# A change to a kernel

A Trainium2 kernel in raw Bass. Each change is traced through the code before it is run; then its result is given, and at the end why.

## The inputs

From the reference program:

~~~python
D_MODEL = 1024
BATCH = 1
SEQ = 256
DEPTH = 1
N_HEADS = 8
HEAD_DIM = 64
ATTN_WIDTH = N_HEADS * HEAD_DIM
ATTN_SCALE = HEAD_DIM ** -0.5
IDX_HEADS = 8
IDX_DIM = 64
IDX_SCALE = (IDX_HEADS ** -0.5) * (IDX_DIM ** -0.5)
TOPK_MAX = 256
Q_BLOCK = 128
CONV_CH = 512
CONV_WIDTH = 31
N_BRANCH = 2
N_BUCKETS = 32
MAX_DISTANCE = 128
N_EXPERTS = 32
TOP_K_EXPERTS = 4
D_EXPERT = 1024
SWIGLU_LIMIT = 7.0
SWIGLU_ALPHA = 1.702
PLE_DIM = 256
LN_EPS = 1e-5
DEEPNORM_ALPHA = (2 * DEPTH) ** 0.25
DEEPNORM_BETA = (8 * DEPTH) ** -0.25
IN_SPLITS = [ATTN_WIDTH, ATTN_WIDTH, ATTN_WIDTH, IDX_HEADS * IDX_DIM, IDX_DIM, IDX_HEADS,
             2 * CONV_CH, D_MODEL, D_MODEL]
IN_COLS = sum(IN_SPLITS)
kernel_name = "hybrid_dsa_conformer_moe_block"
_drawn_inputs = setup_inputs
def setup_inputs(seed: int = 0) -> dict:
    key = jax.random.key(seed)
    ks = jax.random.split(key, 26)
    f32 = jnp.float32
    def nrm(k, shape, fan_in, scale=1.0):
        return jax.random.normal(k, shape, f32) * (scale * fan_in ** -0.5)
    def small(k, shape, s=0.02):
        return jax.random.normal(k, shape, f32) * s
    L = DEPTH
    return {
        "x": jax.random.normal(ks[0], (BATCH, SEQ, D_MODEL), f32),
        "p": jax.random.normal(ks[1], (DEPTH, BATCH, SEQ, PLE_DIM), f32),
        "w_in": nrm(ks[2], (L, D_MODEL, IN_COLS), D_MODEL),
        "b_in": small(ks[3], (L, IN_COLS)),
        "w_o_attn": nrm(ks[4], (L, ATTN_WIDTH, D_MODEL), ATTN_WIDTH),
        "w_dw": nrm(ks[5], (L, CONV_WIDTH, CONV_CH), CONV_WIDTH),
        "b_dw": small(ks[6], (L, CONV_CH)),
        "conv_ln_g": 1.0 + small(ks[7], (L, CONV_CH)),
        "conv_ln_b": small(ks[8], (L, CONV_CH)),
        "w_o_conv": nrm(ks[9], (L, CONV_CH, D_MODEL), CONV_CH),
        "w_out": nrm(ks[10], (L, D_MODEL, D_MODEL), D_MODEL, DEEPNORM_BETA),
        "ln1_g": 1.0 + small(ks[11], (L, D_MODEL)),
        "ln1_b": small(ks[12], (L, D_MODEL)),
        "w_router": nrm(ks[13], (L, D_MODEL, N_EXPERTS), D_MODEL),
        "b_router": small(ks[14], (L, N_EXPERTS), 0.01),
        "w_gate_up": nrm(ks[15], (L, N_EXPERTS, D_MODEL, 2 * D_EXPERT), D_MODEL),
        "b_gate_up": small(ks[16], (L, N_EXPERTS, 2 * D_EXPERT)),
        "w_down": nrm(ks[17], (L, N_EXPERTS, D_EXPERT, D_MODEL), D_EXPERT, DEEPNORM_BETA),
        "b_down": small(ks[18], (L, N_EXPERTS, D_MODEL)),
        "w_ple_gate": nrm(ks[19], (L, D_MODEL, D_MODEL), D_MODEL),
        "w_ple_proj": nrm(ks[20], (L, PLE_DIM, D_MODEL), PLE_DIM, DEEPNORM_BETA),
        "ln2_g": 1.0 + small(ks[21], (L, D_MODEL)),
        "ln2_b": small(ks[22], (L, D_MODEL)),
        "rel_bias": small(ks[23], (N_BUCKETS, N_HEADS), 0.5),
    }
def setup_inputs(seed=0):
    import zlib
    import numpy as np
    out = dict(_drawn_inputs(seed))
    spreads = {}
    factors = {'b_dw': 3.281,
     'conv_ln_g': 4.217,
     'conv_ln_b': 4.547,
     'b_router': 3.382,
     'b_gate_up': 8.0,
     'b_down': 6.627,
     'ln2_g': 2.748,
     'ln2_b': 2.828}
    for name, (base, spread) in spreads.items():
        noise = np.random.default_rng([zlib.crc32(name.encode()), seed]).standard_normal(out[name].shape)
        drawn = base * np.exp(spread * noise) if base else spread * noise
        out[name] = __import__('jax').numpy.asarray(drawn.astype(out[name].dtype))
    for name, factor in factors.items():
        out[name] = (out[name] * factor).astype(out[name].dtype)
    return out
~~~

## The kernel

This version passes the check below. Parts that the changes do not touch are left out, as marked.

~~~python
import concourse.bass as bass
from concourse import mybir
from contextlib import ExitStack
import math
import numpy as np
D, S, P = 1024, 256, 128
NT = S // P
KD = D // P
H, HD = 8, 64
TOPK = min(256, S // 4)
IDX_SCALE = (8 ** -0.5) * (64 ** -0.5)
CW, CC = 31, 512
TAPS = 6
assert (CW - 1) % TAPS == 0
NB = 32
NE, TOPE = 32, 4
PD = 256
CAP = 64
WIDE = 2 * CAP
LIMIT, SW_ALPHA = 7.0, 1.702
EPS = 1e-5
ALPHA = 2 ** 0.25
NEG = -1.0e30
BELOW = -3.0e38
TAKEN = -3.4e38
NOT_THERE = 3.4e38
NMORE = (S - WIDE) // CAP
MORE = NMORE * NE
LIST = NT * P * TOPE // CAP
RANK = 3 * NE + LIST + 1
Q0, K0, V0, QI0 = 0, 512, 1024, 1536
KI0, WI0, CA0, CG0, GA0, GC0, IN_COLS = 2048, 2112, 2120, 2632, 3144, 4168, 5192
NS = 12
ES = 11
SLOT = 2048
PAIR = 2 * SLOT
FRONT = ([("in", QI0, 256), ("in", QI0 + 256, 256), ("in", KI0, 72)]
# ... lines 38 to 43 left out
NF = len(FRONT)
CPE = 6
TILES = ["qi"] * 4 + ["q"] * 4 + ["k"] * 4 + ["a", "a", "g", "g"] * 2 + ["ga"] * 8 + ["gc"] * 8
def rel_bucket_onehot():
    dist = (S - 1) - np.arange(S + P)
    d = np.maximum(dist, 1).astype(np.float32)
    large = 16 + (np.log(d / np.float32(16)) / np.float32(math.log(128 / 16)) * np.float32(16)).astype(np.int32)
    bucket = np.where(dist < 16, dist, np.minimum(large, NB - 1))
    return ((bucket[None, :] == np.arange(NB)[:, None]) & (dist >= 0)[None, :]).astype(np.float32)
def further_passes():
    return np.stack([np.repeat(WIDE + CAP * np.arange(NMORE), NE), np.tile(np.arange(NE), NMORE)], axis=1).astype(np.float32)
class Tally:
    def __init__(self, start=0):
        self.n = start
    def up(self, k=1):
        self.n += k
        return self.n
def program(nc, x, xT, pT, w_in, bT, bki, b_in, w_oa, w_oc, w_out, dwT, convT, ln1T, ln1g, ln1b, w_r, b_r,
            w_gu, bguT, w_dn, b_dn, w_pg, w_pp, ln2g, ln2b, relb, onehot, passes, out, table):
    F32, I32 = mybir.dt.float32, mybir.dt.int32
    ALU, ACT, AX = mybir.AluOpType, mybir.ActivationFunctionType, mybir.AxisListType
    ctx = ExitStack()
    with ctx:
        def sb(name, shape, dt=F32):
            return ctx.enter_context(nc.sbuf_tensor(name, shape, dt))
        def sem(name):
            return ctx.enter_context(nc.semaphore(name))
        ring = sb("ring", [P, NS, SLOT])
        arena = sb("arena", [P, 31575])
        bank = [ctx.enter_context(nc.psum_tensor(f"bank{i}", [P, 512], F32)) for i in range(8)]
        def view(at, n):
            return arena[:, at:at + n]
        x1 = view(0, 2048).rearrange("p (t d) -> p t d", t=NT)
        x_sb = x1
        SC = 2048
        U = CW - 1 + S
# ... lines 80 to 92 left out
        XT = view(SC, 1024).rearrange("p (k q c) -> p k q c", k=KD, q=2)
# ... lines 94 to 102 left out
        EX = 8192
# ... lines 104 to 110 left out
        def wiT_at(t):
            return wiT[:, t * P:(t + 1) * P]
# ... lines 113 to 123 left out
        NC = P // H
# ... lines 125 to 128 left out
        ident, upper, ones = view(o, P), view(o + 2 * P, P), view(o + 3 * P, P)
# ... lines 130 to 146 left out
        NEP = NE + 2
# ... lines 148 to 160 left out
        stats4 = view(o + 1895, 48).rearrange("p (t a b) -> p t a b", t=NT, a=4)
        assert o + 1943 + 512 <= 31575
        relb_sb = sb("relb_sb", [NB, H])
        wr_sb = sb("wr_sb", [P, KD, NE])
        sel = sb("sel", [P, 4 * CAP])[:, :].rearrange("p (t q c) -> p t q c", t=NT, q=2)
        ln1_col = sb("ln1_col", [P, 2 * KD])
        route_sum = sb("route_sum", [P, 2 * NE])
        route_bias = view(EX + 20224, KD * NE).rearrange("p (k e) -> p k e", k=KD)
        picked = sb("picked", [P, NT, NE])
        more = sb("more", [1, LIST + 1], I32)
        wide = sb("wide", [1, NE], I32)
        total = [[bank[2 * t + n] for n in range(2)] for t in range(NT)]
        gate_sum, up_sum, gate_turned, up_turned = bank[4], bank[5], bank[6], bank[7]
        e_in = [sem(f"expert_slot{i}_in") for i in range(ES)]
        more_out = sem("more_out")
        arrived = [sem(f"slot{i}_arrived") for i in range(NS)]
        chunk_used = sem("chunk_used")
        small_in, late_in = sem("small_in"), sem("late_in")
        xT_in, x_in = [sem(f"xT_in{i}") for i in range(4)], sem("x_in")
        first_in = [sem(f"first_in{i}") for i in range(4)]
        warm_ready, no_index = sem("warm_ready"), sem("no_index")
        relb_in, relb_copied = sem("relb_in"), sem("relb_copied")
        tab_out, bias_in, ln_in = sem("tab_out"), sem("bias_in"), sem("ln_in")
        bias_masked = sem("bias_masked")
        consts = sem("consts")
        pool_chain = sem("pool_chain")
        v_chain = sem("v_chain")
        tile_done, tile_out = sem("tile_done"), sem("tile_out")
        wi_done, wi_out, ki_out, wiT_out = sem("wi_done"), sem("wi_out"), sem("ki_out"), sem("wiT_out")
        dots_done, relu_out, relu_used = sem("dots_done"), sem("relu_out"), sem("relu_used")
        score_masked = sem("score_masked")
# ... lines 192 to 221 left out
        t_done, t_read = sem("t_done"), sem("t_read")
        sw_step = sem("sw_step")
        sig_in, sig_out, act_ready = sem("sig_in"), sem("sig_out"), sem("act_ready")
# ... lines 225 to 232 left out
        def wslot(i):
            return ring[:, i % NS, :]
        def w_view(i):
            what, _, n = FRONT[i]
            kt = 4 if what in ("oa", "oc") else KD
            return wslot(i)[:, 0:kt * n].rearrange("p (k c) -> p k c", k=kt)
        src = {"in": w_in, "oa": w_oa, "oc": w_oc, "out": w_out}
        def wait_chunk(eng, i):
            eng.wait_ge(arrived[i % NS], 16 * (i // NS + (i % NS > 0)))
        def front_used(i):
            what, c0, n = FRONT[i]
            if c0 == KI0:
                return wi_done, 1
            if c0 in (V0, V0 + 256) and what == "in":
                return v_done, 2 + 2 * (c0 > V0)
            if what == "in":
                return tile_done, 2 * sum(w == "in" and b != KI0 and not V0 <= b < QI0 for w, b, _ in FRONT[:i + 1])
            if what == "out":
                return mix_done, 2 + c0 // 256
            return y_done, 4 * (i - FRONT.index(("oa", 0, 512)) + 1)
        PP_E = NE - 4
        PP = PP_E * CPE
        NG = NE * CPE + 1
        NMP = NG + 2
        slots, turn_of, slot_no, last_in, filled = list(range(ES)), [0] * ES, [], [], []
        for n in range(NMP + CPE):
            i = slots.pop(0)
            last_in.append(max([m for m in range(n) if slot_no[m] == i], default=-1))
            turn_of[i] += 1
            slot_no.append(i)
            filled.append(16 * turn_of[i])
            if n != PP:
                slots.append(i)
        def slot_of(n):
            i = slot_no[n]
            if i >= NS // 2:
                return extra[i - NS // 2]
            i = 2 * (((NF + 1) // 2 + i) % (NS // 2))
            return ring[:, i:i + 2, :].rearrange("p a d -> p (a d)")
        def load_no(e, c):
            return e * CPE + c + (1 if e >= PP_E else 0)
        def pair_source(e, c):
            if c < 4:
                return w_gu[bass.ds(e, 1), c * 256:(c + 1) * 256, :].rearrange("e (p r) d -> p (e r d)", r=2)
            return w_dn[bass.ds(e, 1), (c - 4) * 512:(c - 3) * 512, :].rearrange("e (p r) d -> p (e r d)", r=4)
        def load_pair(sp, n, e, c):
            sp.dma_start(slot_of(n), pair_source(e, c)).then_inc(e_in[slot_no[n]], 16)
        def pair_read(n):
            e, c = divmod(n - (1 if n > PP else 0), CPE)
            if c == 3:
                return gu_done, 2 * e + 2
            if c == CPE - 1:
                return d_done, 3 * e + 2
            return chunk_used, e * (CPE - 2) + (c + 1 if c < 4 else c)
        lng2, lnb2 = slot_of(NG - 2)[:, 0:D], slot_of(NG - 2)[:, D:2 * D]
        wpp = slot_of(PP)[:, 0:2 * D].rearrange("p (k d) -> p k d", k=2)
        pple = slot_of(PP)[:, 2 * D:4 * D].rearrange("p (t d) -> p t d", t=NT)
        h_sb = slot_of(NG - 1)[:, 0:2 * D].rearrange("p (t d) -> p t d", t=NT)
        hT = slot_of(NG - 1)[:, 2 * D:4 * D].rearrange("p (k t) -> p k t", k=KD)
        x1_rows = x1.rearrange("p t (c m r) -> p t c r m", c=4, r=2)
        h_rows = h_sb.rearrange("p t (c m r) -> p t c r m", c=2, r=4)
        def pg_view(k, j):
            return slot_of(NG + k // 4)[:, (k % 4) * D + j * 256:(k % 4) * D + (j + 1) * 256]
        def mix_bank(t, j):
            if t == 0:
                return bank[4 + j // 2][:, (j % 2) * 256:(j % 2) * 256 + 256]
            return bank[(6, 7, 2, 3)[j]][:, 0:256]
        def turn_bank(t, j):
            return bank[((0, 1, 4, 5), (4, 5, 4, 5))[t][j]]
        def gate_bank(t, j):
            return bank[4 * t + j][:, 0:256]
        def gather(pe, b=4, first=False, ks=range(KD)):
            for k in ks:
                if first and k % 4 == 0:
                    pe.wait_ge(x1_ready, 3 + k // 4)
                for t in range(NT):
                    mm = pe.matmul(bank[b + k // 4][:, (k % 4) * P:(k % 4 + 1) * P], x1_rows[:, t, k // 2, k % 2, :],
                                   sel[:, t, :, :], start=(t == 0), stop=(t == NT - 1))
                if k % 4 == 3:
                    mm.then_inc(gath_done, 1)
        def turn_gates(pe, of):
            for t in range(NT):
                mm = pe.transpose(up_turned[:, t * P:(t + 1) * P], of[:, t].rearrange("p h c -> p (h c)"), ident)
            return mm
        def product(pe, to, rows, w, first, last):
            for half in range(2):
                mm = pe.matmul(to[half * CAP:(half + 1) * CAP, :], rows, w[:, half * 512:(half + 1) * 512],
                               start=first, stop=last)
            return mm
        def turn(pe, rows, to):
            blocks = rows.rearrange("p (m r) -> p r m", r=4)
            for j in range(4):
                mm = pe.transpose(to[:, j * P:(j + 1) * P], blocks[:, j, :], ident)
            return mm
        def down_rows(a, i, r):
            at = r * P + i * CAP
            return a[:, at:at + CAP]
        def combine(pe, q, first=False, last=False, done=None):
            for t in range(NT):
                for n in range(2):
                    a = n * CAP
                    mm = pe.matmul(total[t][n][:, :], G2[a:a + CAP, q, t * P:(t + 1) * P], ysb[a:a + CAP, :],
                                   start=first, stop=last)
                    if done is not None:
                        mm.then_inc(done, 1)
            return mm
        def bias_of(e, g, f, n):
            at = g * 8 + f
            return bgu[:, bass.ds(e, 1), at:at + n].rearrange("p e f -> p (e f)").unsqueeze(2).to_broadcast([P, n, CAP])
        def by_bias(a, n):
            return a.rearrange("p (f c) -> p f c", f=n)
        def swiglu(v, e, b, of_gate, of_up, to, two, n=None):
# ... lines 345 to 350 left out
            v.wait_ge(sw_step, r * 6 + 1)
            nc.vector.tensor_scalar(gt, gt, LIMIT, None, ALU.min).then_inc(sig_in, 1 + skip)
            v.wait_ge(t_done, r * 2 + 2)
            for j in range(2):
                at = slice(256 * j, 256 * j + 256)
                i = nc.vector.tensor_tensor(by_bias(up[:, at], 4), by_bias(of_up[:, at], 4), bias_of(e, 1, 4 * j, 4), ALU.add)
                if j:
                    i.then_inc(t_read, 1 + skip)
                    v.wait_ge(t_read, r + 1)
                elif two:
                    i.then_inc(sw_step, 1)
                    v.wait_ge(sw_step, r * 6 + 2)
                else:
                    i.then_inc(selb_ready, 3)
                    v.wait_ge(selb_ready, (e if n is None else n) * 3 + 3)
                nc.vector.tensor_scalar(up[:, at], up[:, at], LIMIT, -LIMIT, ALU.min, ALU.max
                                        ).then_inc(sw_step, 1 if j else 1 + skip)
                v.wait_ge(sw_step, r * 6 + 3 + 2 * j)
                v.wait_ge(sig_in, r + 1)
                nc.vector.scalar_tensor_tensor(up[:, at], up[:, at], 1.0, gt[:, at], ALU.add, ALU.mult
                                               ).then_inc(sw_step, 1 + 6 * skip * j)
# ... lines 372 to 374 left out
        def sigmoid(a, e, b, two):
            r = e * 2 + b
            a.wait_ge(sig_in, r + 1)
            a.activation(sg, gt, ACT.Sigmoid, scale=SW_ALPHA).then_inc(sig_out, 1 if two else 2)
        def one_hot(v, first):
            nc.vector.tensor_tensor(sel[:, :, :, :],
                                    iota_c[:, 0:CAP].unsqueeze(1).unsqueeze(1).to_broadcast([P, NT, 2, CAP]),
                                    slot1[:, :, bass.ds(first, 2)].unsqueeze(3).to_broadcast([P, NT, 2, CAP]),
                                    ALU.is_equal).then_inc(sel_ready, 1)
        def gates_by_slot(v, first, n0):
            v.wait_ge(sel_ready, n0)
            for q in range(2):
                for t in range(NT):
                    nc.vector.tensor_tensor(
                        selg[:, q, t, :, :], sel[:, t, q:q + 1, :].to_broadcast([P, 2, CAP]),
                        gate[:, t, bass.ds(first + q, 1)].unsqueeze(2).to_broadcast([P, 2, CAP]),
                        ALU.mult).then_inc(selg_ready if (q, t) == (1, 1) else selg_part, 1)
        def select(v, first, n0):
            one_hot(v, first)
            gates_by_slot(v, first, n0)
        def select_second(v, e, q):
# ... lines 396 to 402 left out
            for t in range(NT):
                nc.vector.tensor_tensor(
                    selg[:, q, t, :, :], sel_b[:, t, :].unsqueeze(1).to_broadcast([P, 2, CAP]),
                    gate[:, t, bass.ds(e, 1)].unsqueeze(2).to_broadcast([P, 2, CAP]),
                    ALU.mult).then_inc(selg_part if t == 0 else selb_ready, 1)
        def xt_out(a, n, b0=4):
            for b in range(2):
                a.wait_ge(gath_done, (n - 1) * 2 + (b + 1))
                a.activation(XT[:, 4 * b:4 * b + 4, :, :], bank[b0 + b][:, :].rearrange("p (k q c) -> p k q c", k=4, q=2),
                             ACT.Identity).then_inc(xt_half if b == 0 else xt_ready, 1)
        def read_flag(eng, flag, e):
            if e == 1:
                eng.wait_ge(more_out, 1)
            eng.reg_load(flag, wide[0:1, e:e + 1] if e < NE else more[0:1, LIST:LIST + 1])
        with nc.Block() as block:
            @block.sync
            def _(sp):
# ... lines 420 to 431 left out
                def early(n):
                    load_pair(sp, n, n // CPE, n % CPE)
                def into_ring(n):
                    for i in (NF + 2 * n - NS + 1, NF + 2 * n - NS + 2):
                        sp.wait_ge(*front_used(i if i < NF else i - NS))
                    early(n)
                into_ring(0)
# ... lines 439 to 456 left out
                for n in range(ES, NG):
                    sp.wait_ge(*pair_read(last_in[n]))
                    if n == PP:
                        sp.dma_start(wpp, w_pp.rearrange("(k p) d -> p k d", p=P)).then_inc(e_in[slot_no[n]], 16)
                    else:
                        load_pair(sp, n, *divmod(n - (1 if n > PP else 0), CPE))
                for m in range(2):
                    n = NG + m
                    sp.wait_ge(*pair_read(last_in[n]))
                    sp.dma_start(slot_of(n), w_pg[m * 512:(m + 1) * 512, :].rearrange("(p r) d -> p (r d)", r=4)
                                 ).then_inc(e_in[slot_no[n]], 16)
                sp.wait_ge(*pair_read(NG - 2))
                sp.dma_start(lng2, ln2g.partition_broadcast(P)).then_inc(ln_in, 16)
# ... lines 470 to 484 left out
            def _(g):
                n = Tally()
                g.memset(ident, 0.0).then_inc(pool_chain, 1)
                g.memset(upper, 1.0).then_inc(pool_chain, 1)
                g.memset(u_sb[:, :, 0:CW - 1], 0.0).then_inc(consts, 1)
# ... lines 490 to 494 left out
                g.iota(iota_c, [[1, WIDE]], base=1, channel_multiplier=0,
                       allow_small_or_imprecise_dtypes=True).then_inc(consts, 1)
                g.iota(iota_e, [[1, NE]], base=0, channel_multiplier=0,
                       allow_small_or_imprecise_dtypes=True).then_inc(consts, 1)
                g.wait_ge(pool_chain, 2)
                g.affine_select(out=ident, in_=ident, compare_op=ALU.not_equal, fill=1.0, base=0,
# ... lines 501 to 522 left out
            def _(pe):
                tiles = Tally()
                def two(i, lo=0):
                    wait_chunk(pe, i)
                    for j in range(2):
                        n = tiles.n
                        if n >= 4:
                            pe.wait_ge(tile_out, n - 3)
                        w = w_view(i)
                        for k in range(KD):
                            mm = pe.matmul(bank[n % 4][:, lo:S], w[:, k, j * P:(j + 1) * P], xT_sb[:, k, lo:S],
                                           start=(k == 0), stop=(k == KD - 1))
                        mm.then_inc(tile_done, 1)
                        tiles.up()
# ... lines 537 to 550 left out
                pe.wait_ge(relb_copied, 1)
                pe.matmul(bank[7][:, 0:S + P], relb_copies, oneh_sb[:, :], start=True, stop=True).then_inc(tab_done, 1)
                two(1, TOPK)
                wait_chunk(pe, 2)
# ... lines 555 to 568 left out
                def dots(g):
# ... lines 570 to 577 left out
                    for h in (g, g + 1):
                        a = (h % 2) * 64
                        pe.matmul(bank[4 + h % 4][:, P:3 * P], qiT[a:a + 64, h // 2, P:S], kiT[a:a + 64, 0:S],
                                  start=True, stop=True).then_inc(dots_done, 1)
                dots(0)
                dots(2)
# ... lines 584 to 598 left out
                for g in range(0, H, 2):
# ... lines 600 to 607 left out
                    for h in (g, g + 1):
                        a = (h % 2) * 64
                        pe.matmul(bank[4 + h % 4][:, P:3 * P], qT[a:a + 64, h // 2, P:S], kT[a:a + 64, h // 2, :],
                                  start=True, stop=True).then_inc(lg_done, 1)
                for i in range(10, 17):
                    two(i)
                def turn_probs(h):
                    if h >= 2:
                        pe.wait_ge(pt_out, h - 1)
                    for j, at in enumerate((0, P, 2 * P)):
                        mm = pe.transpose(bank[4 + h % 2][:, j * P:(j + 1) * P], logit[:, h, at:at + P], ident)
                    mm.then_inc(pt_done, 1)
                def times_values(g):
                    pe.wait_ge(pt_out, g + 2)
                    for lo, t, first, last in ((0, 0, True, True), (P, 0, True, False), (S, 1, False, True)):
                        for h in (g, g + 1):
                            a, to = (h % 2) * 64, slice(min(lo, P), min(lo, P) + P)
                            mm = pe.matmul(bank[6][a:a + 64, to], v_sb[:, t, h * 64:h * 64 + 64],
                                           pT_h[:, h % 2, lo:lo + P], start=first, stop=last)
                            if lo == S:
                                mm.then_inc(pv_done, 1)
                pe.wait_ge(sums_ready, 2)
                pe.wait_ge(lg_out, 8)
                pe.matmul(bank[7][:, 0:2 * NE], ones, route_sum[:, :], start=True, stop=True).then_inc(sums_done, 1)
                pe.wait_ge(probs_ready, 2)
                for g in range(0, H, 2):
# ... lines 634 to 639 left out
                    if g == 4:
                        pe.wait_ge(conv_y, 1)
                        pe.matmul(bank[7][:, 0:S], ones, ch_sum, start=True, stop=True).then_inc(mean_done, 1)
                pe.wait_ge(sq_ready, 1)
                pe.wait_ge(mean_out, 1)
                pe.matmul(bank[7][:, 0:S], ones, ch_sum, start=True, stop=True).then_inc(var_done, 1)
                pe.wait_ge(attn_out, 4)
                pe.wait_ge(tile_out, 36)
                def project(i0, rhs, n0):
                    for c in range(8):
                        i = i0 + c // 4
                        if c % 4 == 0:
                            wait_chunk(pe, i)
                        n = n0 + c
                        if n >= 4:
                            pe.wait_ge(y_out, n - 3)
                        for k in range(4):
                            mm = pe.matmul(bank[n % 4][:, 0:S], w_view(i)[:, k, (c % 4) * P:(c % 4 + 1) * P],
                                           rhs[:, k, :], start=(k == 0), stop=(k == 3))
                        mm.then_inc(y_done, 1)
# ... lines 660 to 662 left out
                def mix(t, j, ks=range(KD)):
                    for k in ks:
                        if t == 0 and k == 0:
                            wait_chunk(pe, 25 + j)
                        if t == 0 and j == 0:
                            pe.wait_ge(merged_ready, k + 1)
                        mm = pe.matmul(mix_bank(t, j), merged[:, k, t * P:(t + 1) * P], w_view(25 + j)[:, k, :],
                                       start=(k == 0), stop=(k == KD - 1))
                    if k == KD - 1 and (t == 1 or j == 3):
                        mm.then_inc(mix_done, 1)
                def turn_res(t, j):
                    pe.wait_ge(res_ready, 4 * t + j + 1)
                    if t == 1:
                        pe.wait_ge(rt_out, 3 + j)
                    for k in range(2):
                        mm = pe.transpose(turn_bank(t, j)[:, k * P:(k + 1) * P],
                                          res[:, t, (2 * j + k) * P:(2 * j + k + 1) * P], ident)
                    mm.then_inc(rt_done, 1)
                def route(t, ks):
                    for k in ks:
                        if k % 2 == 0:
                            pe.wait_ge(rt_out, 4 * t + k // 2 + 1)
                        mm = pe.matmul(bank[t][:, 0:NE], resT[:, k, t * P:(t + 1) * P], wr_sb[:, k, :],
                                       start=(k == 0), stop=(k == KD - 1))
                    if k == KD - 1:
                        mm.then_inc(rl_done, 1)
# ... lines 689 to 702 left out
                def keep_clock(n):
                    for _ in range(n):
                        pe.matmul(bank[0][:, 0:S], ident, resT[:, 0, :], start=True, stop=True)
# ... lines 706 to 713 left out
                pe.matmul(bank[6][:, NE:2 * NE], upper, mask[:, 1, 0:NE], start=True, stop=False)
                pe.matmul(bank[6][:, NE:2 * NE], ones, mask[:, 0, 0:NE], start=False, stop=True).then_inc(cum_done, 1)
                for t in range(NT):
                    pe.matmul(bank[4][0:1, 0:NE], ones[:, 0:1], mask[:, t, 0:NE], start=(t == 0), stop=(t == NT - 1))
# ... lines 718 to 726 left out
                pe.wait_ge(wide_ready, 2)
                read_flag(pe, flag, 0)
                gather(pe, 0, True, range(4, KD))
                pe.wait_ge(more_ready, 1)
                pe.matmul(bank[6][0:MORE, RANK:RANK + 1], upper[0:MORE, 0:MORE], need, start=True, stop=True
                          ).then_inc(rank_done, 1)
                top = nc.cur_bb
                def list_further():
                    pe.wait_ge(more_ready, 2)
                    pe.matmul(bank[6][0:1, 3 * NE:3 * NE + LIST], expert_no, place, start=True, stop=True)
                    pe.matmul(bank[6][0:1, 3 * NE + LIST:3 * NE + LIST + 1], need, ones[0:MORE, 0:1], start=True,
                              stop=True).then_inc(list_done, 1)
                def pair(n):
                    pe.wait_ge(e_in[slot_no[n]], filled[n])
                    return slot_of(n)
                def use_gate_up(e, q, weights, wait_xt=False):
                    def part(k, g, w):
                        return product(pe, (gate_sum, up_sum)[g], XT[:, k, q, :], w[:, g * 1024:(g + 1) * 1024],
                                       k == 0, k == KD - 1)
                    for k in range(KD - 2):
                        if k % 2 == 0:
                            w = weights(k // 2)
                        if wait_xt and k % 4 == 0:
                            pe.wait_ge((xt_half, xt_ready)[k // 4], 1)
                        at = slice(k % 2 * SLOT, (k % 2 + 1) * SLOT)
                        part(k, 0, w[:, at])
                        mm = part(k, 1, w[:, at])
                        if k % 2 == 1:
                            mm.then_inc(chunk_used, 1)
                    w = weights(3)
                    for g in range(2):
                        part(KD - 2, g, w[:, 0:SLOT])
                        part(KD - 1, g, w[:, SLOT:PAIR]).then_inc(gu_done, 1)
                def use_gate_up_twice(e, q, weights):
                    for k in range(KD):
                        if k % 2 == 0:
                            pair_w = weights(k // 2)
                        w = pair_w[:, k % 2 * SLOT:(k % 2 + 1) * SLOT]
                        for g, to in enumerate((gate_turned, up_turned)):
                            product(pe, to, XT_b[:, k, :], w[:, g * 1024:(g + 1) * 1024], k == 0, k == KD - 1)
                        for g, to in enumerate((gate_sum, up_sum)):
                            mm = product(pe, to, XT[:, k, q, :], w[:, g * 1024:(g + 1) * 1024], k == 0, k == KD - 1)
                            if k == KD - 1:
                                mm.then_inc(gu_done, 1)
                        if k in (1, 3, 5):
                            mm.then_inc(chunk_used, 1)
                def use_down(e, weights):
                    pe.wait_ge(t_read, e * 2 + 2)
                    for i in range(2):
                        w = weights(4 + i)
                        for r in range(4):
                            if i == 0 and r % 2 == 0:
                                pe.wait_ge(act_ready, e * 4 + (1 + r // 2))
                            mm = product(pe, gate_turned, down_rows(act, i, r), w[:, r * 1024:(r + 1) * 1024],
                                         (i, r) == (0, 0), (i, r) == (1, 3))
                        if i == 0:
                            mm.then_inc(chunk_used, 1)
                    mm.then_inc(d_done, 3)
                def use_down_twice(e, weights):
                    if e % 2 == 1 and e < NE - 1:
                        pe.wait_ge(xt_ready, e // 2 + 2)
                    pe.wait_ge(act_ready, 4 * e + 2)
                    for i in range(2):
                        w = weights(4 + i)
                        first, second = (act, up_sum), (act_b, gate_turned)
                        for a, to in ((first, second), (second, first))[i]:
                            if i == 0 and to is gate_turned:
                                pe.wait_ge(t_read, 2 * e + 2)
                                pe.wait_ge(act_ready, 4 * e + 4)
                            for r in range(4):
# ... lines 797 to 800 left out
                        if i == 0:
                            mm.then_inc(chunk_used, 1)
                def rows_of(e, q, last=False, done=None):
                    pe.wait_ge(rows_out, e * 2 + 2)
                    combine(pe, q, last=last, done=done)
                def next_gather(e):
                    pe.wait_ge(sel_ready, e // 2 + 2)
                    gather(pe)
                def before(e):
                    if e == 0:
                        pe.wait_ge(bias_rows, 32)
                        pe.wait_ge(bias_ready, 1)
                        combine(pe, 1, first=True)
                    else:
                        rows_of(e - 1, 1 - e % 2)
                def turn_bias(to):
                    pe.wait_ge(bias_gates, 1)
                    for t in range(NT):
                        mm = pe.transpose(to[:, t * P:(t + 1) * P], gate_rows[:, t, :], ident)
                    mm.then_inc(bias_turned, 1)
                def embed(e):
                    t = (e - PP_E) // 2
                    if t == 0:
                        pe.wait_ge(ple_in, 16)
                        pair(PP)
                    for j, to in enumerate((gate_sum, up_sum)):
                        for k in range(2):
                            mm = pe.matmul(to[:, :], pT_sb[:, k, t * P:(t + 1) * P], wpp[:, k, j * 512:(j + 1) * 512],
                                           start=(k == 0), stop=(k == 1))
                        mm.then_inc(pple_done, 1)
                def embedded(e):
                    if e > PP_E and e % 2 == 1:
                        pe.wait_ge(pple_out, 2 * ((e - PP_E) // 2 + 1))
                def one_round(e):
                    q = e % 2
                    weights = lambda c: pair(load_no(e, c))
                    turn_gates(pe, selg[:, q]).then_inc(sgt_done, 3)
                    embedded(e)
                    use_gate_up(e, q, weights, e == 0)
                    if e == 0:
                        list_further()
                    for j, (rows, to) in enumerate(((h_gate, gate_turned), (h_up, up_turned))):
                        pe.wait_ge(h_out, 4 * e + 1 + j)
                        if j:
                            pe.wait_ge(g2_out, 3 * e + 3)
                        elif e:
                            pe.wait_ge(rows_out, 2 * e)
                        else:
                            pe.wait_ge(more_out, 1)
                        turn(pe, rows, to).then_inc(t_done, 1 + 2 * j)
                    read_flag(pe, flag, e + 1)
                    if e == 0:
                        turn_bias(gate_sum)
                    before(e)
                    if q == 1 and e < NE - 1:
                        next_gather(e)
                    if e in (PP_E, PP_E + 2):
                        embed(e)
                    use_down(e, weights)
                def two_rounds(e):
                    q = e % 2
                    weights = lambda c: pair(load_no(e, c))
                    turn_gates(pe, selg[:, q]).then_inc(sgt_done, 1)
                    embedded(e)
                    if e == 0:
                        list_further()
                        pe.wait_ge(more_out, 1)
                        turn_bias(gate_turned)
                        pe.wait_ge(xt_ready, 1)
                    pe.wait_ge(selb_ready, 3 * e + 1)
                    for k in range(KD):
                        for t in range(NT):
                            mm = pe.matmul(gate_sum[:, k * CAP:(k + 1) * CAP], x1_rows[:, t, k // 2, k % 2, :],
                                           sel_b[:, t, :], start=(t == 0), stop=(t == NT - 1))
                    mm.then_inc(sgt_done, 1)
                    pe.wait_ge(g2_out, 3 * e + 2)
                    if e:
                        pe.wait_ge(rows_out, 2 * e)
                    else:
                        pe.wait_ge(bias_ready, 1)
                    use_gate_up_twice(e, q, weights)
                    read_flag(pe, flag, e + 1)
                    for j, (rows, to) in enumerate(((h_gate, gate_sum), (h_up, up_sum))):
                        pe.wait_ge(h_out, 4 * e + 1 + j)
                        turn(pe, rows, to).then_inc(t_done, 1)
                        if j == 0:
                            before(e)
                    for j, (rows, to) in enumerate(((h_gate, gate_turned), (h_up, up_turned))):
                        pe.wait_ge(h_out, 4 * e + 3 + j)
                        turn(pe, rows, to).then_inc(t_done, 1)
                    pe.wait_ge(t_read, 2 * e + 1)
                    pe.wait_ge(selb_ready, 3 * e + 3)
                    for t in range(NT):
                        mm = pe.transpose(gate_sum[:, t * P:(t + 1) * P],
                                          selg[:, q, t].rearrange("p h c -> p (h c)"), ident)
                    mm.then_inc(sgt_done, 1)
                    if q == 1 and e < NE - 1:
                        pe.wait_ge(g2_out, 3 * e + 3)
                        next_gather(e)
                    use_down_twice(e, weights)
                    pe.wait_ge(rows_out, 2 * e + 1)
                    pe.wait_ge(g2_out, 3 * e + 3)
                    combine(pe, 1 - q).then_inc(d_done, 1)
                    pe.wait_ge(rows_out, 2 * e + 2)
                    if e in (PP_E, PP_E + 2):
                        embed(e)
# ... lines 907 to 945 left out
                with pe.Fori(0, n_more) as r:
                    e = r + NE
                    def weights(c):
                        n = NMP + c
                        pe.wait_ge(e_in[slot_no[n]], r * 16 + filled[n])
                        return slot_of(n)
                    pe.wait_ge(sel_ready, r + (NE // 2 + 1))
# ... lines 953 to 964 left out
                for t in range(NT):
                    for n in range(2):
                        pe.matmul(total[t][n][:, :], ident, gate[:, 0, NE:NE + 1].to_broadcast([P, 512]),
                                  start=False, stop=True).then_inc(comb_done, 1)
                pe.br("pe_last")
                nc.switch_bb("pe_end", parent=top)
            @block.scalar
            def _(a):
# ... lines 973 to 991 left out
                def evac(dst, func, bias, scale=1.0, lo=0):
                    n = cnt.n
                    a.wait_ge(tile_done, n + 1)
                    a.activation(dst, bank[n % 4][:, lo:S], func, bias=bias, scale=scale).then_inc(tile_out, 1)
                    cnt.up()
# ... lines 997 to 1031 left out
                def conv_pair(c):
                    for j in range(2):
                        evac(cy[:, 2 * c + j, :], ACT.Identity, bT_sb[:, 12 + 2 * c + j:13 + 2 * c + j])
                    for j in range(2):
                        evac(cg[:, 2 * c + j, :], ACT.Sigmoid, bT_sb[:, 16 + 2 * c + j:17 + 2 * c + j])
# ... lines 1037 to 1062 left out
                def root(t):
                    a.wait_ge(var1, t + 1)
                    a.activation(rstd[:, t:t + 1], mv[:, t, 1:2], ACT.Sqrt, bias=epsc).then_inc(std1, 1)
                def turned(t, j):
                    a.wait_ge(rt_done, 4 * t + j + 1)
                    a.activation(resT[:, 2 * j:2 * j + 2, t * P:(t + 1) * P],
                                 turn_bank(t, j)[:, 0:2 * P].rearrange("p (k t) -> p k t", k=2), ACT.Identity
                                 ).then_inc(rt_out, 1)
# ... lines 1071 to 1079 left out
                flag = a.alloc_register("act_two_rounds")
                def gates_out(e, q, of, to, skip):
                    a.wait_ge(sgt_done, e * 3 + to)
                    a.activation(G2[:, q, :], of[:, 0:S], ACT.Identity).then_inc(g2_out, 1 + skip)
                def sums_out(e):
                    for j, (rows, of) in enumerate(((h_gate, gate_sum), (h_up, up_sum))):
                        a.wait_ge(gu_done, e * 2 + (1 + j))
                        a.activation(rows, of[:, :], ACT.Identity).then_inc(h_out, 1 + 2 * j)
                def rows_from(of, to):
                    a.activation(ysb, of[:, :], ACT.Identity).then_inc(rows_out, to)
                def next_gathered(e):
                    if e % 2 == 1 and e < NE - 1:
                        xt_out(a, e // 2 + 2)
                def bias_out(of):
                    a.wait_ge(bias_turned, 1)
                    a.activation(G2[:, 1, :], of[:, 0:S], ACT.Identity).then_inc(bias_ready, 1)
                def embedded(e):
                    if e in (PP_E, PP_E + 2):
                        t = (e - PP_E) // 2
                        for j, of in enumerate((gate_sum, up_sum)):
                            a.wait_ge(pple_done, 2 * t + j + 1)
                            a.activation(pple[:, t, j * 512:(j + 1) * 512], of[:, :], ACT.Identity).then_inc(pple_out, 1)
                def one_round(e):
                    gates_out(e, e % 2, up_turned, 3, 2)
                    sums_out(e)
                    if e == 0:
                        bias_out(gate_sum)
                    read_flag(a, flag, e + 1)
                    sigmoid(a, e, 0, False)
                    next_gathered(e)
                    embedded(e)
                    a.wait_ge(d_done, 3 * e + 3)
                    rows_from(gate_turned, 2)
                def two_rounds(e):
                    q = e % 2
                    gates_out(e, q, up_turned, 1, 0)
                    if e == 0:
                        bias_out(gate_turned)
                    a.wait_ge(sgt_done, 3 * e + 2)
                    a.activation(XT_b, gate_sum[:, :].rearrange("p (k c) -> p k c", k=KD), ACT.Identity
                                 ).then_inc(g2_out, 1)
                    for j, (rows, of) in enumerate(((h_gate, gate_sum), (h_up, up_sum))):
                        a.wait_ge(gu_done, 2 * e + 1 + j)
                        a.activation(rows, of[:, :], ACT.Identity).then_inc(h_out, 1)
                    read_flag(a, flag, e + 1)
                    for j, (rows, of) in enumerate(((h_gate, gate_turned), (h_up, up_turned))):
                        a.wait_ge(t_done, 4 * e + 1 + j)
                        a.activation(rows, of[:, :], ACT.Identity).then_inc(h_out, 1)
                    sigmoid(a, e, 0, True)
                    gates_out(e, 1 - q, gate_sum, 3, 0)
                    next_gathered(e)
                    sigmoid(a, e, 1, True)
                    a.wait_ge(d_done, 3 * e + 1)
                    rows_from(gate_turned, 1)
                    a.wait_ge(d_done, 3 * e + 3)
                    rows_from(up_sum, 1)
                    embedded(e)
# ... lines 1137 to 1174 left out
            def _(v):
# ... lines 1176 to 1248 left out
                for half in range(2):
# ... lines 1250 to 1267 left out
                    if half == 0:
# ... lines 1269 to 1271 left out
                        for t, (lo, n) in enumerate(((0, P), (P, S))):
                            nc.vector.tensor_tensor(logit[:, :, lo:lo + n], logit[:, :, lo:lo + n],
                                                    ssum[:, t, :].unsqueeze(2).to_broadcast([P, H, n]), ALU.mult
                                                    ).then_inc(probs_ready, 1)
                def sum_channels(of, done):
                    nc.vector.tensor_tensor(ch_pair, of[:, 0:2, :], of[:, 2:4, :], ALU.add).then_inc(v_chain, 1)
                    v.wait_ge(v_chain, c.up())
                    nc.vector.tensor_tensor(ch_sum, ch_pair[:, 0, :], ch_pair[:, 1, :], ALU.add).then_inc(done, 1)
# ... lines 1280 to 1293 left out
                def merge(n):
                    v.wait_ge(y_done, n + 1)
                    b = bank[n % 4][:, 0:S]
                    if n < 8:
                        nc.vector.tensor_tensor(merged[:, n, :], b, sga[:, n, :], ALU.mult).then_inc(y_out, 1)
                    else:
                        m = n - 8
                        nc.vector.tensor_tensor(sgc[:, m, :], b, sgc[:, m, :], ALU.mult).then_inc(y_out, 1)
                        v.wait_ge(y_out, n + 1)
                        nc.vector.tensor_tensor(merged[:, m, :], merged[:, m, :], sgc[:, m, :], ALU.add
                                                ).then_inc(merged_ready, 1)
# ... lines 1305 to 1322 left out
                def residual(t, j):
                    at = slice(j * 256, (j + 1) * 256)
                    v.wait_ge(mix_done, 1 if t == 0 else 2 + j)
                    nc.vector.scalar_tensor_tensor(res[:, t, at], x_sb[:, t, at], ALPHA, mix_bank(t, j),
                                                   ALU.mult, ALU.add).then_inc(res_ready, 1)
                    v.wait_ge(res_ready, 4 * t + j + 1)
                    nc.vector.bn_stats(stats4[:, t, j, :], res[:, t, at]).then_inc(v_chain, 1)
                    c.up()
                def moments(t):
                    v.wait_ge(v_chain, c.n)
                    nc.vector.bn_aggr(mv[:, t, :], stats4[:, t, :, :]).then_inc(var1, 1)
                    v.wait_ge(var1, t + 1)
                    v.wait_ge(ln_in, 32)
                def scale(t, j):
                    at = slice(j * 512, (j + 1) * 512)
                    nc.vector.scalar_tensor_tensor(x1[:, t, at], res[:, t, at], mv[:, t, 0:1], lng1[:, at],
                                                   ALU.subtract, ALU.mult).then_inc(v_chain, 1)
                    c.up()
                def one_over(t):
                    v.wait_ge(std1, t + 1)
                    nc.vector.reciprocal(rstd[:, t:t + 1], rstd[:, t:t + 1]).then_inc(v_chain, 1)
                    v.wait_ge(v_chain, c.up())
                def shift(t, j):
                    at = slice(j * 512, (j + 1) * 512)
                    v.wait_ge(v_chain, c.n)
                    nc.vector.scalar_tensor_tensor(x1[:, t, at], x1[:, t, at], rstd[:, t:t + 1], lnb1[:, at],
                                                   ALU.mult, ALU.add).then_inc(x1_ready, 1)
# ... lines 1350 to 1421 left out
                def next_pair(e):
                    if e % 2 == 1 and e < NE - 1:
                        v.wait_ge(sgt_done, 3 * e + 3)
                        select(v, e + 1, e // 2 + 2)
                def list_out():
                    v.wait_ge(list_done, 1)
                    nc.vector.tensor_copy(more[:, :], bank[6][0:1, 3 * NE:3 * NE + LIST + 1]).then_inc(more_out, 1)
                def one_round(e):
                    next_pair(e)
                    if e == 0:
                        list_out()
                    read_flag(v, flag, e + 1)
                    swiglu(v, e, 0, gate_turned, up_turned, act, False)
                def two_rounds(e):
                    if e == 0:
                        list_out()
                    select_second(v, e, e % 2)
                    read_flag(v, flag, e + 1)
                    swiglu(v, e, 0, gate_sum, up_sum, act, True)
                    next_pair(e)
                    swiglu(v, e, 1, gate_turned, up_turned, act_b, True)
# ... lines 1443 to 1503 left out
_INS = ["x", "xT", "pT", "w_in", "bT", "bki", "b_in", "w_oa", "w_oc", "w_out", "dwT", "convT", "ln1T", "ln1g", "ln1b", "w_r",
        "b_r", "w_gu", "bguT", "w_dn", "b_dn", "w_pg", "w_pp", "ln2g", "ln2b", "relb", "onehot", "passes"]
def kernel(x, p, w_in, b_in, w_o_attn, w_dw, b_dw, conv_ln_g, conv_ln_b, w_o_conv, w_out, ln1_g, ln1_b,
# ... lines 1507 to 1511 left out
    def rows(a):
        return _np.asarray(a).reshape(-1, P).T
# ... lines 1514 to 1531 left out
    for name in _INS:
        a = _np.ascontiguousarray(given[name])
        arrays[f"in_{name}"] = a
        args.append(nc.dram_tensor(f"in_{name}", a.shape, _mybir.dt.from_np(a.dtype), kind="ExternalInput").ap())
    out = nc.dram_tensor("out_0", (S, D), _mybir.dt.float32, kind="ExternalOutput").ap()
    table = nc.dram_tensor("bias_table", (P, H, S + P), _mybir.dt.float32, kind="Internal").ap()
# ... lines 1538 to 1541 left out
~~~

## The check

Each version is built for the chip and then run in the instruction-level simulator with its race detector on. The run must end, and the outputs must be finite and agree with the reference within bounds. A version can fail by a data race, a semaphore race, a deadlock, NaN or inf, wrong values, a read of memory that it has not written, or a refusal by the build. The simulator fills memory that was never written with NaN and refuses most reads of bytes that still belong to an earlier tile.

## Change 1, to the kernel above

~~~diff
--- before.py
+++ after.py
@@ -254,11 +254,12 @@
         PP = PP_E * CPE
         NG = NE * CPE + 1
         NMP = NG + 2
+        LAST = NE * CPE - 2
         slots, turn_of, slot_no, last_in, filled = list(range(ES)), [0] * ES, [], [], []
         for n in range(NMP + CPE):
             i = slots.pop(0)
             last_in.append(max([m for m in range(n) if slot_no[m] == i], default=-1))
-            turn_of[i] += 1
+            turn_of[i] += 2 if n == LAST else 1
             slot_no.append(i)
             filled.append(16 * turn_of[i])
             if n != PP:
@@ -276,6 +277,13 @@
                 return w_gu[bass.ds(e, 1), c * 256:(c + 1) * 256, :].rearrange("e (p r) d -> p (e r d)", r=2)
             return w_dn[bass.ds(e, 1), (c - 4) * 512:(c - 3) * 512, :].rearrange("e (p r) d -> p (e r d)", r=4)
         def load_pair(sp, n, e, c):
+            if n == LAST:
+                to = slot_of(n).rearrange("p (r d) -> p r d", r=2)
+                of = w_gu[bass.ds(e, 1), c * 256:(c + 1) * 256, :].rearrange("e (p r) d -> p (e r) d", r=2)
+                for g in range(2):
+                    sp.dma_start(to[:, :, g * 1024:(g + 1) * 1024], of[:, :, g * 1024:(g + 1) * 1024]
+                                 ).then_inc(e_in[slot_no[n]], 16)
+                return
             sp.dma_start(slot_of(n), pair_source(e, c)).then_inc(e_in[slot_no[n]], 16)
         def pair_read(n):
             e, c = divmod(n - (1 if n > PP else 0), CPE)
@@ -739,7 +747,7 @@
                 def pair(n):
                     pe.wait_ge(e_in[slot_no[n]], filled[n])
                     return slot_of(n)
-                def use_gate_up(e, q, weights, wait_xt=False):
+                def use_gate_up(e, q, weights, wait_xt=False, halved=False):
                     def part(k, g, w):
                         return product(pe, (gate_sum, up_sum)[g], XT[:, k, q, :], w[:, g * 1024:(g + 1) * 1024],
                                        k == 0, k == KD - 1)
@@ -753,8 +761,10 @@
                         mm = part(k, 1, w[:, at])
                         if k % 2 == 1:
                             mm.then_inc(chunk_used, 1)
-                    w = weights(3)
+                    w = slot_of(LAST) if halved else weights(3)
                     for g in range(2):
+                        if halved:
+                            pe.wait_ge(e_in[slot_no[LAST]], filled[LAST] - 16 * (1 - g))
                         part(KD - 2, g, w[:, 0:SLOT])
                         part(KD - 1, g, w[:, SLOT:PAIR]).then_inc(gu_done, 1)
                 def use_gate_up_twice(e, q, weights):
@@ -771,7 +781,7 @@
                         if k in (1, 3, 5):
                             mm.then_inc(chunk_used, 1)
                 def use_down(e, weights):
-                    pe.wait_ge(t_read, e * 2 + 2)
+                    pe.wait_ge(sig_in, e * 2 + 2)
                     for i in range(2):
                         w = weights(4 + i)
                         for r in range(4):
@@ -836,7 +846,7 @@
                     weights = lambda c: pair(load_no(e, c))
                     turn_gates(pe, selg[:, q]).then_inc(sgt_done, 3)
                     embedded(e)
-                    use_gate_up(e, q, weights, e == 0)
+                    use_gate_up(e, q, weights, e == 0, e == NE - 1)
                     if e == 0:
                         list_further()
                     for j, (rows, to) in enumerate(((h_gate, gate_turned), (h_up, up_turned))):
@@ -857,6 +867,9 @@
                     if e in (PP_E, PP_E + 2):
                         embed(e)
                     use_down(e, weights)
+                def keep_busy(n):
+                    for _ in range(n):
+                        pe.matmul(up_sum[:, 0:S], ident, x1[:, 0, 0:S], start=True, stop=True)
                 def two_rounds(e):
                     q = e % 2
                     weights = lambda c: pair(load_no(e, c))
@@ -867,12 +880,16 @@
                         pe.wait_ge(more_out, 1)
                         turn_bias(gate_turned)
                         pe.wait_ge(xt_ready, 1)
+                    keep_busy(1)
                     pe.wait_ge(selb_ready, 3 * e + 1)
                     for k in range(KD):
+                        if k % 2:
+                            keep_busy(1)
                         for t in range(NT):
                             mm = pe.matmul(gate_sum[:, k * CAP:(k + 1) * CAP], x1_rows[:, t, k // 2, k % 2, :],
                                            sel_b[:, t, :], start=(t == 0), stop=(t == NT - 1))
                     mm.then_inc(sgt_done, 1)
+                    keep_busy(2)
                     pe.wait_ge(g2_out, 3 * e + 2)
                     if e:
                         pe.wait_ge(rows_out, 2 * e)
~~~

### Trace

1. The diff, hunk by hunk.
 - Table: `LAST = NE * CPE - 2` = 190, and `turn_of[i] += 2 if n == LAST else 1` alters `filled` for that slot from load 190 on.
 - `load_pair`: load 190 becomes two DMAs from the sync queue (columns 0:1024 and 1024:2048 of both row blocks), each adding 16 to `e_in[slot_no[190]]`.
 - `use_gate_up`: with `halved`, PE waits `filled[LAST] - 16 * (1 - g)` before the g products.
 - `use_down`: `t_read` at 2e+2 becomes `sig_in` at 2e+2; the write that follows goes to `gate_turned`, bank 6.
 - `one_round`: `halved` is true for e = 31.
 - `keep_busy`: matmuls from `ident` and `x1[:, 0, 0:S]` into `up_sum` (bank 5), columns 0:256, one at the head of `two_rounds`, one at each odd k, two after the gather.

2. Is 190 the intended load? `load_no(31, 3)` = 186 + 3 + 1 = 190, and the sync loop gives `divmod(190 - 1, 6)` = (31, 3). Both name the fourth gate/up pair of the last expert. For load 190 with t turns taken earlier, `filled[190]` = 16(t+2), and the two DMAs bring 16t to 16t+32. A later load in that slot gets 16(t+3), which matches the total. `two_rounds(31)` goes through `pair(190)` and waits for the full amount. Counts agree.

3. Shapes of the halves. The source rows 768:1024 with r = 2 give [128, 2, 2048]; the slot of 4096 splits into [128, 2, 2048]. Each DMA moves [128, 2, 1024]. For g = 0, `part(6, 0, ...)` reads slot columns 0:1024 and `part(7, 0, ...)` reads 2048:3072, which is exactly half 0. For g = 1 the reads are 1024:2048 and 3072:4096, exactly half 1. The layout is right and the partition stays in dim 0.

4. Does the partial wait prove that half 0 landed? Sync issues the two `dma_start` calls back to back:
 - `for g in range(2): sp.dma_start(...).then_inc(e_in[slot_no[n]], 16)`, with no wait between them.
 - PE for g = 0 waits `filled[LAST] - 16` = 16t+16; for g = 1 it waits 16t+32.
 Before them the slot was drained: `sp.wait_ge(*pair_read(last_in[n]))` means the earlier load had been consumed, so the semaphore stands at 16t. Each DMA runs on several SDMA engines, each of which posts its own +1 when its share lands. The Trainium skill's DMA page says that an intermediate value does not tell which bytes have landed, and that two DMAs in flight on one semaphore let the wait for the first pass on the second's early completions; completion is not FIFO per issuing engine.
 By hand: if 15 engines finish both shares and one has finished neither, the value is 16t+30, past 16t+16, while the slow engine's partitions of half 0 are still old. PE would then read the columns of half 0 with DMA writes outstanding. Nothing else orders them: between the wait and `part(KD - 2, 0, ...)` there is no other instruction. The wait for g = 1 is at the full count and is sound. The wait for g = 0 can therefore be met by different sets of increments.

5. Is that wait reached? The unchanged loads use one semaphore per slot and only reload it after its reader is done, so only load 190 has two transfers open on one slot semaphore. The path needs `one_round(31)`. Mean load is 256·4/32 = 32 rows against `CAP` = 64, so the last expert is very probably in one round. The dispatch lines are left out, but a single round for e = 31 is the ordinary case.

6. Is `sig_in` enough for `use_down`? In `swiglu` with two False, the line `ALU.min).then_inc(sig_in, 1 + skip)` is taken to add 2 for a single round, as the old `t_read` line did, giving 2e+2. It waits `sw_step` at 6r+1, evidently from the operation that forms `gt` from `of_gate`; that line is left out. So the read of bank 6 precedes, and PE may write bank 6. The vector reads still running are of `up_turned`, bank 7, a different bank, so no bank conflict arises.
 Where another expert follows, the next PE write of bank 7 is the next `turn_gates`. `use_down` waits `act_ready` at 4e+2 before r = 2, and the second act half follows the second `up` read (whose increment is `t_read`). That order holds as far as the printed lines go.

7. `keep_busy` at the head of `two_rounds`: who last used bank 5?
 - After a previous `one_round`, PE had waited `h_out` for `h_up` before turning it, so ACT's read of `up_sum` is over.
 - After a previous `two_rounds`, `pe.wait_ge(rows_out, 2 * e + 2)` closes ACT's read in `rows_from(up_sum, 1)`.
 - After `embed` at 28 or 30, the call `embedded(e)` at 29 or 31 waits `pple_out` at 2 or 4 and stands before `keep_busy(1)`.
 - After `next_gather` at odd e, bank 5 holds k = 4..7 and ACT's `xt_out` reads it. Following `use_down_twice`, `xt_ready` at e//2+2 was already waited. Following `use_down`, no printed wait on it appears; `one_round` for even e above 0 needs it for XT anyway, so it may stand in the left-out dispatch (907 to 945). This place stays open, and applies only when an even expert after an odd single round takes two rounds.

8. `keep_busy` elsewhere. In the k loop it starts bank 5 while `gate_sum` accumulates in bank 4; start clears bits of its own bank only, by the PSUM page. `mm` still names the last gather matmul, so `mm.then_inc(sgt_done, 1)` is unmoved. The two calls after it write bank 5 while ACT reads banks 7, 6 (for e = 0) and 4; `use_gate_up_twice` then restarts bank 5 with k == 0. Operands `ident` and `x1` were both used earlier, in the transposes and the gathers. [128,128] by [128,256] into fp32 is legal.

9. Could there be a hang? The raised target is met by two increments of 16, and `sig_in` at 2e+2 is produced without needing `use_down`. No cycle appears.

10. Weighing. The fault certain in the code's ordering is the wait at `filled[LAST] - 16`, which increments of either half's DMA can meet; a possible data race on half 0 is its consequence. The open point in step 7 depends on unseen lines and a two-round expert. The race detector should be expected to report the semaphore `e_in[slot_no[190]]` as ambiguous when the last expert is reached.

Verdict before the run: it fails with a semaphore race (chance of passing: 8 in 100).

### Result

The version failed with a semaphore race.

~~~text
SemaphoreRace: PE (I-4178) waits for semaphore $105 expert_slot5_in >= 288, which can be met by SP (I-491) (incremented it to 288) and also by SP (I-492) (incremented it to 304): on hardware the wait may pass after either.
~~~

## Trying a fix

Step 4 found this fault. The target 288 is `filled[LAST] - 16` on `expert_slot5_in`; I-491 and I-492 are the DMAs of halves 0 and 1, taking it from 272 to 288 and 304. Each half needs its own semaphore, and `pair(190)` must await both.

~~~diff
--- before.py
+++ after.py
@@ -173,4 +173,5 @@
         gate_sum, up_sum, gate_turned, up_turned = bank[4], bank[5], bank[6], bank[7]
         e_in = [sem(f"expert_slot{i}_in") for i in range(ES)]
+        last_up_in = sem("last_up_in")
         more_out = sem("more_out")
         arrived = [sem(f"slot{i}_arrived") for i in range(NS)]
@@ -260,5 +261,5 @@
             i = slots.pop(0)
             last_in.append(max([m for m in range(n) if slot_no[m] == i], default=-1))
-            turn_of[i] += 2 if n == LAST else 1
+            turn_of[i] += 1
             slot_no.append(i)
             filled.append(16 * turn_of[i])
@@ -283,5 +284,5 @@
                 for g in range(2):
                     sp.dma_start(to[:, :, g * 1024:(g + 1) * 1024], of[:, :, g * 1024:(g + 1) * 1024]
-                                 ).then_inc(e_in[slot_no[n]], 16)
+                                 ).then_inc(last_up_in if g else e_in[slot_no[n]], 16)
                 return
             sp.dma_start(slot_of(n), pair_source(e, c)).then_inc(e_in[slot_no[n]], 16)
@@ -747,4 +748,6 @@
                 def pair(n):
                     pe.wait_ge(e_in[slot_no[n]], filled[n])
+                    if n == LAST:
+                        pe.wait_ge(last_up_in, 16)
                     return slot_of(n)
                 def use_gate_up(e, q, weights, wait_xt=False, halved=False):
@@ -765,5 +768,5 @@
                     for g in range(2):
                         if halved:
-                            pe.wait_ge(e_in[slot_no[LAST]], filled[LAST] - 16 * (1 - g))
+                            pe.wait_ge(*((last_up_in, 16) if g else (e_in[slot_no[LAST]], filled[LAST])))
                         part(KD - 2, g, w[:, 0:SLOT])
                         part(KD - 1, g, w[:, SLOT:PAIR]).then_inc(gu_done, 1)
~~~

Half 0 alone now raises `expert_slot5_in` from 272 to 288, and half 1 alone raises `last_up_in` to 16, so each wait has one source. With one turn per load again, load 200 in the same slot ends at 304, as counted. `pair(190)` waits for both halves if expert 31 takes two rounds. One more semaphore should fit. The remaining risk is bank 5 in step 7, which likely rests on a wait in the left-out dispatch. Chance of passing: 86 in 100.

The patched version passed the check.

The run confirms that one semaphore for each half removes the race and that the counts close; the patched version was not run on a chip. This cures the fault: the g = 0 products still start while half 1 may be in flight, and nothing of the change is given up. `pair(190)` serves a two-round expert 31. No run tested that wait alone, and the bank 5 point of step 7 still rests on left-out lines.

## Why change 1 failed

The rule that decides the case comes from the Trainium skill's DMA page: with two DMAs in flight on one semaphore, a wait for the first can be filled by the second's engine completions, so a partial count does not show that half 0 landed. Before the change, each slot's semaphore had one load open at a time, PE waited for its full count, and the slot was reloaded only after its reader was done.

On hardware the values could be wrong: the first products could read stale slot columns on partitions not yet written (not run).

The trace in hindsight. Step 4 decided it, and steps 2 and 3 hold: the totals and the layout of the halves were sound, and only the partial target was not. Step 5's doubt whether the wait is reached is settled at least for the built program, since the message names it. Steps 6 and 7 leaned on left-out lines (the `gt` operation in `swiglu`, the dispatch). The patched version keeps `sig_in` and `keep_busy` unchanged; its pass speaks for the simulated run, not for the chip or for branches that run did not take.

To carry over. When one load is split into two DMAs so that a consumer can start on the first part, check what can meet the wait for the first part. If both DMAs may be in flight at that wait, a partial count on a shared semaphore does not identify which transfer landed, and each part needs its own semaphore. A shared one is sound where the second DMA is ordered after the first has landed or after the consumer's wait, or where the consumer waits for the full count of both.
